# A change to a kernel

A Trainium2 kernel in Tile for eight cores. Each change is traced through the code before it is run; then its result is given, and at the end why.

## The inputs

From the reference program:

~~~python
D_MODEL = 1024
BATCH = 1
SEQ = 1024
DEPTH = 1
D_MIX = D_MODEL
RWKV_WIDTH = D_MIX // 2
RWKV_HEAD = 64
RWKV_HEADS = RWKV_WIDTH // RWKV_HEAD
GMLP_WIDTH = D_MIX - RWKV_WIDTH
GMLP_GROUPS = 8
GMLP_GROUP_DIM = GMLP_WIDTH // GMLP_GROUPS
CHUNK = 128
DECAY_LORA = 64
AAA_LORA = 64
GATE_LORA = 128
D_FF = 2816
RMS_EPS = 1e-6
GN_EPS = 64e-5
LN_EPS = 1e-5
FFN_RES_SCALE = 0.5
D_SHIFT = 3 * RWKV_WIDTH + DECAY_LORA + AAA_LORA + GATE_LORA
D_IN = D_SHIFT + 2 * GMLP_WIDTH
kernel_name = "hymba_rwkv7_gmlp_macaron"
_first_inputs = setup_float32
_narrow_inputs = setup_float32
~~~

The reference program's inputs, by name, type and shape, before any split over the cores:

~~~text
x: bfloat16 [1, 1024, 1024]
ffn1_norm: bfloat16 [1, 1024]
ffn1_w1: bfloat16 [1, 1024, 2816]
ffn1_w3: bfloat16 [1, 1024, 2816]
ffn1_w2: bfloat16 [1, 2816, 1024]
mix_norm: bfloat16 [1, 1024]
w_in: bfloat16 [1, 1024, 2816]
mu_shift: bfloat16 [1, 1792]
w0: bfloat16 [1, 512]
w_lora_up: bfloat16 [1, 64, 512]
a0: bfloat16 [1, 512]
a_lora_up: bfloat16 [1, 64, 512]
g_lora_up: bfloat16 [1, 128, 512]
k_k: bfloat16 [1, 512]
k_a: bfloat16 [1, 512]
r_k: bfloat16 [1, 8, 64]
gn_w: bfloat16 [1, 512]
gn_b: bfloat16 [1, 512]
sgu_ln_g: bfloat16 [1, 512]
sgu_ln_b: bfloat16 [1, 512]
sgu_w: bfloat16 [1, 8, 128, 128]
sgu_b: bfloat16 [1, 8, 128]
w_out: bfloat16 [1, 1024, 1024]
ffn2_norm: bfloat16 [1, 1024]
ffn2_w1: bfloat16 [1, 1024, 2816]
ffn2_w3: bfloat16 [1, 1024, 2816]
ffn2_w2: bfloat16 [1, 2816, 1024]
final_norm: bfloat16 [1024]
~~~

## The kernel

This version passes the check below. Parts that the changes do not touch are left out, as marked.

~~~python
from concourse import mybir
import concourse.bass as bass
import concourse.tile as tile
from concourse.replica_groups import get_cc_xor_peer_info
BF = mybir.dt.bfloat16
F32 = mybir.dt.float32
U16 = mybir.dt.uint16
ACT = mybir.ActivationFunctionType
ALU = mybir.AluOpType
AX = mybir.AxisListType.X
M8 = ("core_a", "core_b", "hbm")
GROUPS = [list(range(8))]
KAPPA = -0.6065306597126334
FT = ((0, 128), (128, 128), (256, 96))
def input_shard_spec():
    return {
        "ffn1_w1": (None, None, M8),
        "ffn1_w3": (None, None, M8),
        "ffn1_w2": (None, M8, None),
        "ffn2_w1": (None, None, M8),
        "ffn2_w3": (None, None, M8),
        "ffn2_w2": (None, M8, None),
        "w0": (None, M8),
        "w_lora_up": (None, None, M8),
        "a0": (None, M8),
        "a_lora_up": (None, None, M8),
        "g_lora_up": (None, None, M8),
        "k_k": (None, M8),
        "k_a": (None, M8),
        "r_k": (None, M8, None),
        "gn_w": (None, M8),
        "gn_b": (None, M8),
    }
def bc(ap, n):
    return ap.unsqueeze(1).broadcast_to([ap.shape[0], n, ap.shape[1]])
def bl(ap, n):
    return ap.unsqueeze(2).broadcast_to([ap.shape[0], ap.shape[1], n])
def kernel(tc, ins, outs):
# ... lines 39 to 45 stand in the diff
        ap = es.enter_context(tc.sbuf_pool(name="acts", bufs=1))
        pp = es.enter_context(tc.psum_pool(name="ps", bufs=8))
        def bank(dt=F32):
            return pp.tile([128, 512 if dt == F32 else 1024], dt, name="bank", tag="bank")
        SYNC = mybir.DependencyInfo(mybir.DependencyClass.Sync, mybir.DependencyReason.DATA)
        xin = ins["x"][0]
        n1c = cp.tile([128, 8], BF, name="n1c")
        with nc.allow_non_contiguous_dma(reason="small"):
            D.dma_start(out=n1c[:], in_=ins["ffn1_norm"][0].rearrange("(k p) -> p k", p=128))
        xrt = [ap.tile([128, 4, 1024], BF, name=f"xr{i}", tag=f"part{i}") for i in range(2)]
        xr = [xrt[i // 4][:, i % 4, :] for i in range(8)]
        for i in range(4):
            D.dma_start(out=xr[i], in_=xin[i * 128:(i + 1) * 128, :])
        def load_ffn(n, after=None):
            class Q:
                def dma_start(self, **k):
                    i = nc.sync.dma_start(**k)
                    if after is not None:
                        tc.add_manual_dep(i.ins, after, SYNC, reason="after the exchanges")
            D = Q()
            w1 = wp.tile([128, 8, 352], BF, name=f"w1_{n}", tag="w1")
            w3 = wp.tile([128, 8, 352], BF, name=f"w3_{n}", tag="w3")
            w2 = wp.tile([128, 3, 1024], BF, name=f"w2_{n}", tag="w2")
            s1 = ins[f"ffn{n}_w1"][0].rearrange("(k p) f -> p k f", p=128)
            s3 = ins[f"ffn{n}_w3"][0].rearrange("(k p) f -> p k f", p=128)
            cut = (0, 1, 2, 4, 6, 8) if n == 1 else (0, 8)
            for k0, k1 in zip(cut, cut[1:]):
                D.dma_start(out=w1[:, k0:k1, :], in_=s1[:, k0:k1, :])
                D.dma_start(out=w3[:, k0:k1, :], in_=s3[:, k0:k1, :])
            if n == 1:
                for i in range(4, 8):
                    D.dma_start(out=xr[i], in_=xin[i * 128:(i + 1) * 128, :])
            D.dma_start(out=w2[:, 0:2, :], in_=ins[f"ffn{n}_w2"][0][0:256, :].rearrange("(k p) f -> p k f", p=128))
            D.dma_start(out=w2[0:96, 2, :], in_=ins[f"ffn{n}_w2"][0][256:352, :])
            return w1, w3, w2
        f1 = load_ffn(1)
        xo = ap.tile([128, 1024], BF, name="xo")
        D.dma_start(out=xo[:], in_=xin[bass.ds(pid * 128, 128), :])
        winp = tc.sbuf_pool(name="winp", bufs=1)
# ... lines 85 to 87 left out
        gtmp = {(n, i): wpl.tile([128, 512], d, name=f"{n}{i}") for n, d in (("a1", F32), ("s1", BF), ("a3", BF)) for i in range(2)}
# ... lines 89 to 91 left out
        D.dma_start(out=mixg[:], in_=ins["mix_norm"][0:1, :].broadcast_to([128, 1024]))
        for a in range(0, 8, 2):
            D.dma_start(out=win[:, a:a + 2, :], in_=wsrc[:, a:a + 2, 0:1792])
        wba = wp.tile([128, 8, 672], BF, name="wba")
        hv = cp.tile([128, 10, 64], BF, name="hv")
        W0, A0, KK, KA, RK, GW, GB, MU = 0, 1, 2, 3, 4, 5, 6, 7
        for i, nm in enumerate(("w0", "a0", "k_k", "k_a", "r_k", "gn_w", "gn_b")):
            s = ins[nm][0] if nm == "r_k" else ins[nm]
            D.dma_start(out=hv[:, i, :], in_=s[0:1, :].broadcast_to([128, 64]))
        mus = ins["mu_shift"][0:1, 0:1536].rearrange("o (i h j) -> o i h j", i=3, h=8)
        for i in range(3):
            D.dma_start(out=hv[:, MU + i, :], in_=mus[:, i, bass.ds(pid, 1), :].rearrange("o h j -> o (h j)").broadcast_to([128, 64]))
        mul = cp.tile([128, 2], BF, name="mul")
        with nc.allow_non_contiguous_dma(reason="small"):
            D.dma_start(out=mul[:], in_=ins["mu_shift"][0, 1536:1792].rearrange("(k p) -> p k", p=128))
        wup = cp.tile([128, 128], BF, name="wup")
        G.memset(wup[:], 0.0)
        D.dma_start(out=wup[0:64, 0:64], in_=ins["w_lora_up"][0])
        D.dma_start(out=wup[64:128, 64:128], in_=ins["a_lora_up"][0])
        gup = cp.tile([128, 64], BF, name="gup")
        D.dma_start(out=gup[:], in_=ins["g_lora_up"][0])
        D.dma_start(out=wba[:], in_=wsrc[:, :, 1792:2464])
        wout = wp.tile([128, 8, 1024], BF, name="wout", tag="wout")
        n2g = cp.tile([128, 1024], BF, name="n2g")
        fng = cp.tile([128, 1024], BF, name="fng")
        def late_loads(after):
            for i in (D.dma_start(out=wout[:], in_=ins["w_out"][0].rearrange("(k p) f -> p k f", p=128)),
                      D.dma_start(out=n2g[:], in_=ins["ffn2_norm"][0:1, :].broadcast_to([128, 1024])),
                      D.dma_start(out=fng[:], in_=ins["final_norm"][:].unsqueeze(0).broadcast_to([128, 1024]))):
                tc.add_manual_dep(i.ins, after, SYNC, reason="after the exchanges")
        lng = cp.tile([128, 512], BF, name="lng")
        D.dma_start(out=lng[:], in_=ins["sgu_ln_g"][0:1, :].broadcast_to([128, 512]))
        lnb = cp.tile([128, 512], BF, name="lnb")
        D.dma_start(out=lnb[:], in_=ins["sgu_ln_b"][0:1, :].broadcast_to([128, 512]))
        wsg = ap.tile([128, 8, 128], BF, name="wsg")
        D.dma_start(out=wsg[:], in_=ins["sgu_w"][0].rearrange("g t s -> t g s"))
        sgb8 = cp.tile([8, 128], BF, name="sgb8")
        D.dma_start(out=sgb8[:], in_=ins["sgu_b"][0])
# ... lines 130 to 132 left out
        idn = cp.tile([128, 128], BF, name="idn")
        G.memset(idn[:], 0.0)
        sel(idn[:], [[-1, 128]], 1, 0, ALU.not_equal, 1.0)
        epsc = cp.tile([128, 4], F32, name="epsc")
        for i, e in enumerate((1e-6, 1e-5, 64e-5, 0.0)):
            V.memset(epsc[:, i:i + 1], e)
# ... lines 139 to 146 left out
        class Act:
            def _note(self, i):
                if acts["set"] is not None:
                    tc.add_manual_dep(i.ins, acts["set"], NOSYNC, reason="order")
                acts["prev"].append(i.ins.name)
                return i
            def activation(self, *a, **k):
                return self._note(nc.scalar.activation(*a, **k))
            def copy(self, *a, **k):
                return self._note(nc.scalar.copy(*a, **k))
            def mul(self, *a, **k):
                return self._note(nc.scalar.mul(*a, **k))
        S = Act()
        def act_set(name):
            p = nc.scalar.preload_act_table_set(name)
            for q in acts["prev"]:
                tc.add_manual_dep(p.ins, q, NOSYNC, reason="order")
            if not acts["prev"] and acts["set"] is not None:
                tc.add_manual_dep(p.ins, acts["set"], NOSYNC, reason="order")
            acts["prev"], acts["set"] = [], p.ins.name
        LNEXP, SILU, GELU = "natural_log_exp_and_others", "silu_and_others", "gelu_and_others"
        hT = [[ap.tile([128, 512], BF, name=f"hT{f}_{h}", tag=f"hT{f}_{h}") for h in range(2)] for f in range(3)]
        def up_wide(fw, rhs, th, mid=None):
            us = [(bank(), bank()) for _ in FT]
            for k in range(8):
                if mid is not None:
                    mid(k)
                for (fo, fn), u in zip(FT, us):
                    for w, o in ((fw[0], u[0]), (fw[1], u[1])):
                        T.matmul(o[0:fn, :], lhsT=w[:, k, fo:fo + fn], rhs=rhs(k, th), start=k == 0, stop=k == 7)
            return [(f, FT[f][1], th, us[f][0], us[f][1]) for f in range(3)]
        def up_one(fw, rhs, th, f):
            fo, fn = FT[f]
            u1, u3 = bank(), bank()
            for w, u in ((fw[0], u1), (fw[1], u3)):
                for k in range(8):
                    T.matmul(u[0:fn, :], lhsT=w[:, k, fo:fo + fn], rhs=rhs(k, th), start=k == 0, stop=k == 7)
            return f, fn, th, u1, u3
# ... lines 185 to 198 stand in the diff
                        for f, (fo, fn) in enumerate(FT):
                            T.matmul(ps[:, 0:cw], lhsT=hT[f][tt // 4][0:fn, (tt % 4) * 128:(tt % 4 + 1) * 128],
                                     rhs=w2[0:fn, f, co:co + cw], start=f == 0, stop=f == 2)
                        if tt % 2 == 0:
                            S.mul(part[q][:, tt, :], ps[:, 0:cw], 0.5)
                        else:
# ... lines 205 to 210 stand in the diff
            S.activation(rs[:], rs[:], ACT.Exp, scale=-0.5)
            return rs
        xT = [ap.tile([128, 8, 512], BF, name=f"xT{h}", tag=f"actT{h}") for h in range(2)]
        ones = cp.tile([128, 128], F32, name="ones")
        V.memset(ones[:], 1.0)
        def stage1(h, kss):
            for ks in kss:
                bs = {k2: bank(BF) for k2 in ks}
                for i in range(4):
                    for k2 in ks:
                        for kk in range(2):
                            T.transpose(bs[k2][:, kk * 512 + i * 128: kk * 512 + (i + 1) * 128], xr[h * 4 + i][:, (k2 * 2 + kk) * 128:(k2 * 2 + kk + 1) * 128], idn[:])
                for k2 in ks:
                    for kk in range(2):
                        V.tensor_scalar(xT[h][:, k2 * 2 + kk, :], bs[k2][:, kk * 512:(kk + 1) * 512], n1f[:, k2 * 2 + kk:k2 * 2 + kk + 1], None, ALU.mult)
        def stage1_sq(h):
            ss = ap.tile([128, 4], F32, name="ss", tag="ss", bufs=2)
            for i in range(4):
                jk = ap.tile([128, 1024], BF, name="junk", tag="junk", bufs=2)
                S.activation(jk[:], xr[h * 4 + i], ACT.Square, scale=1.0 / 32, accum_out=ss[:, i:i + 1])
            return rms_scale(ss[:], 4)
        def stage1b(h, rs):
            dg = dgt[0]
            for i in range(4):
                V.tensor_scalar(dg[:, i, :], idn[:], rs[:, i:i + 1], None, ALU.mult)
            b = bank()
            T.matmul(b[:], lhsT=ones[:], rhs=dg[:].rearrange("p a b -> p (a b)"), start=True, stop=True)
            V.tensor_copy(rsb[h][:], b[:])
        def gated1(f, fn, th, u1, u3):
            a1, s1, a3 = (gtmp[n, (f + th) % 2] for n in ("a1", "s1", "a3"))
            V.tensor_tensor(a1[0:fn, :], u1[0:fn, :], rsb[th][0:fn, :], ALU.mult)
            S.activation(s1[0:fn, :], a1[0:fn, :], ACT.Silu)
            V.tensor_tensor(a3[0:fn, :], u3[0:fn, :], rsb[th][0:fn, :], ALU.mult)
            V.tensor_tensor(hT[f][th][0:fn, :], a3[0:fn, :], s1[0:fn, :], ALU.mult)
        ET = mybir.EngineType
        r1 = lambda k, th: xT[th][:, k, :]
        with tc.manual_schedule(engines={ET.PE, ET.Activation, ET.DVE}):
            act_set(LNEXP)
            wz = bank()
            for i in range(7):
                T.matmul(wz[:], lhsT=zero[:, 0:128], rhs=zero[:], start=i == 0, stop=i == 6)
            stage1(0, ((0, 1, 2, 3),))
            s0 = stage1_sq(0)
            s1_ = stage1_sq(1)
            act_set(SILU)
            def mid(k):
                if k == 4:
                    stage1b(0, s0)
                if k == 5:
                    stage1(1, ((0, 1),))
                if k == 7:
                    stage1(1, ((2, 3),))
            us = up_wide(f1, r1, 0, mid)
            stage1b(1, s1_)
            pend = list(us)
            for f in range(3):
                gated1(*pend.pop(0))
                pend.append(up_one(f1, r1, 1, f))
            for u in pend:
# ... lines 270 to 276 stand in the diff
            cw = PIECES[q][1]
            rows = res + [recv[q][:, r, :] for r in range(8)]
            for i, rr_ in enumerate(rows):
                T.matmul(b[:, 0:cw], lhsT=idn[:], rhs=rr_, start=i == 0, stop=i == len(rows) - 1)
            return b
        def normed(src, pieces, gain, out, keep=None):
            ss = ap.tile([128, len(pieces)], F32, name="ss2", tag=f"ss2{len(pieces)}", bufs=2)
            xg = ap.tile([128, 1024], F32, name="xg", tag="xg")
            for q, (co, cw) in enumerate(pieces):
                jk = ap.tile([128, 1024], BF, name="junk", tag="junk", bufs=2)
                S.activation(jk[:, 0:cw], src[q], ACT.Square, scale=1.0 / 32, accum_out=ss[:, q:q + 1])
                V.tensor_tensor(xg[:, co:co + cw], src[q], gain[:, co:co + cw], ALU.mult)
            s1 = ap.tile([128, 1], F32, name="s1", tag="s1", bufs=2)
            V.tensor_reduce(s1[:], ss[:], AX, ALU.add)
            rs = rms_scale(s1[:], 1)
            if keep is not None:
                co, cw = pieces[-1]
                V.tensor_copy(keep[:, co:co + cw], src[-1])
            V.tensor_scalar(out[0], xg[:, 0:512], rs[:, 0:1], None, ALU.mult)
            S.activation(out[1], xg[:, 512:1024], ACT.Copy, scale=rs[:, 0:1])
            if keep is not None:
                for q, (co, cw) in enumerate(pieces[:-1]):
                    V.tensor_copy(keep[:, co:co + cw], src[q])
        def warm(n):
            b = bank()
            for i in range(n):
                T.matmul(b[:], lhsT=zero[:, 0:128], rhs=zero[:], start=i == 0, stop=i == n - 1)
        x1 = ap.tile([128, 1024], F32, name="x1", tag="x1")
        h2 = ap.tile([128, 1024], BF, name="h2", tag="h2")
        h2T = ap.tile([128, 8, 128], BF, name="h2T")
        def rms_late(get, pieces, gain, h, hT_, keep):
            n = len(pieces)
            ss = ap.tile([128, n], F32, name="ss2", tag=f"ss2{n}", bufs=2)
# ... lines 310 to 312 left out
            def gained(q):
                co, cw = pieces[q]
                V.tensor_tensor(h[:, co:co + cw], src[q], gain[:, co:co + cw], ALU.mult)
                jk = ap.tile([128, 1024], BF, name="junk", tag="junk", bufs=2)
                S.activation(jk[:, 0:cw], src[q], ACT.Square, scale=1.0 / 32, accum_out=ss[:, q:q + 1])
            def turned(q):
                co, cw = pieces[q]
                b = bank(BF)
                for k in range(co // 128, (co + cw) // 128):
                    T.transpose(b[:, k * 128 - co:(k + 1) * 128 - co], h[:, k * 128:(k + 1) * 128], idn[:])
                o, i = hT_[:, co // 128:(co + cw) // 128, :], b[:, 0:cw].rearrange("p (k t) -> p k t", t=128)
                V.tensor_copy(o, i) if q == last else S.copy(o, i)
# ... lines 325 to 331 left out
            s1 = ap.tile([128, 1], F32, name="s1", tag="s1", bufs=2)
            V.tensor_reduce(s1[:], ss[:], AX, ALU.add)
            rs = rms_scale(s1[:], 1)
            rp = ap.tile([128, 2], BF, name="rp", tag="rp", bufs=2)
            V.tensor_copy(rp[:, 0:1], rs[:])
            V.tensor_tensor(rp[:, 1:2], rs[:], rp[:, 0:1], ALU.subtract)
            def kept():
                for q, (co, cw) in enumerate(pieces):
                    V.tensor_copy(keep[:, co:co + cw], src[q])
            return rs, rp, kept
        with tc.manual_schedule(engines={ET.PE, ET.Activation, ET.DVE}):
            def x1b(q):
                co, cw = PIECES[q]
                return reduce_recv(q, [xo[:, co:co + cw]])[:, 0:cw]
            rs2, rp2, kept1 = rms_late(x1b, PIECES, mixg, h2, h2T, x1)
        def two_terms(x, name, after=None):
            hi = ap.tile([128, 1024], BF, name=f"{name}h", tag="xh")
            lo_ = ap.tile([128, 1024], BF, name=f"{name}l", tag="xl")
            i = G.tensor_copy(hi[:], x[:])
            if after is not None:
                tc.add_manual_dep(i.ins, after, SYNC, reason="after the exchanges")
            G.tensor_tensor(lo_[:], x[:], hi[:], ALU.subtract)
            return hi, lo_
# ... lines 355 to 367 left out
        G.tensor_tensor(l_in[:], c_in[:], half[:], ALU.subtract)
        l_ex = cp.tile([128, 128], BF, name="l_ex")
        G.tensor_tensor(l_ex[:], c_ex[:], half[:], ALU.subtract)
        hones = cp.tile([128, 2], BF, name="hones")
        G.tensor_copy(hones[:, 0:1], half[:, 0:1])
        G.tensor_tensor(hones[:, 1:2], onesr[:, 0:1], half[:, 0:1], ALU.subtract)
# ... lines 374 to 408 left out
        G.tensor_scalar(muc[:], muf[:], -1.0, 1.0, ALU.mult, ALU.add)
        for j in range(2):
            G.tensor_scalar(dmu[:, j, :], idn[:], muf[:, j:j + 1], None, ALU.mult)
            G.tensor_scalar(dmi[:, j, :], idn[:], muc[:, j:j + 1], None, ALU.mult)
        for i, mm_ in enumerate((muc, muf)):
            G.tensor_scalar(aup[64:128, i, :], wup[64:128, 64:128], mm_[64:128, 0:1], None, ALU.mult)
        wsT = cp.tile([128, 8, 128], BF, name="wsT")
        def spatial():
            wsb = bank(BF)
            for g in range(8):
                T.transpose(wsb[:, g * 128:(g + 1) * 128], wsg[:, g, :], idn[:])
            S.copy(wsT[:].rearrange("p g t -> p (g t)"), wsb[:])
# ... lines 421 to 424 left out
        def to_T(src, nk, name):
            dst = ap.tile([128, nk, 128], BF, name=name)
            h = nk // 2
            for e in range(2):
                b = bank(BF)
                for k in range(h):
                    T.transpose(b[:, k * 128:(k + 1) * 128], src[:, (e * h + k) * 128:(e * h + k + 1) * 128], idn[:])
                o, i = dst[:, e * h:(e + 1) * h, :], b[:, 0:h * 128].rearrange("p (k t) -> p k t", k=h)
                S.copy(o, i) if e else V.tensor_copy(o, i)
            return dst
        def proj(c0, b=None, k0=0, k1=8, gm=False):
            b = b if b is not None else bank()
            for k in range(k0, k1):
# ... lines 438 to 447 left out
        for z in (zall[0][:], zall[1][:, 0:4, :]):
            tc.add_manual_dep(G.memset(z.bitcast(F32), 0.0).ins, mark["cast"], SYNC, reason="after the sends")
        for i in range(4):
            G.tensor_copy(zall[1][:, 4 + i, :].rearrange("p (c t) -> p c t", c=4), bc(idn[:], 4))
# ... lines 452 to 466 left out
        def m4(m, b):
            return m[:].unsqueeze(1).broadcast_to([128, 4, 64 // b, b])
        class St:
            pass
        R = [St(), St()]
        for g in range(2):
            R[g].g, R[g].c0 = g, 4 * g
        r0, r1 = R
        A = St()
        def ex_bcast(cc, q, out, in_, **kw):
            inc = cc.remote_dma_broadcast_einops(out, in_, remote_sem=cc.sems[q], **kw)
            cc.wait_inc(cc.sems[q], inc, acquire=[out])
        def proj_ev(i, b, eng):
            if eng:
                S.activation(f3(prkv[:, i]), b[:], ACT.Copy, scale=rs2[:, 0:1])
            else:
                V.tensor_scalar(f3(prkv[:, i]), b[:], rs2[:, 0:1], None, ALU.mult)
        def gate_mm(g):
            R[g].gb = bank()
            T.matmul(R[g].gb[:], lhsT=dmi[:, 1, :], rhs=rl[1][:, 1 + g * 512:1 + (g + 1) * 512], start=True, stop=False)
            T.matmul(R[g].gb[:], lhsT=dmu[:, 1, :], rhs=rl[1][:, g * 512:(g + 1) * 512], start=False, stop=True)
        def gate_th(g):
            R[g].sg = t([128, 512], BF, "sg")
            S.activation(R[g].sg[:], R[g].gb[:], ACT.Tanh, scale=0.5)
        def gate_up():
            A.Lg = bank()
            T.matmul(A.Lg[:], lhsT=onesr[:], rhs=guph[:].unsqueeze(1).broadcast_to([128, 8, 64]), start=True, stop=False)
            for c in range(8):
                T.matmul(A.Lg[:, c * 64:(c + 1) * 64], lhsT=R[c // 4].sg[:, (c % 4) * 128:(c % 4 + 1) * 128], rhs=guph[:], start=False, stop=c == 7)
        def gate_out():
            A.gt = t8(BF, "gt")
            S.copy(f3(A.gt[:]), A.Lg[:])
            A.gw = t8(BF, "gw")
            G.tensor_tensor(A.gw[:], A.gt[:], hvb(GW), ALU.mult)
        def decay_lora(g):
# ... lines 502 to 504 left out
            R[g].thp = ap.tile([128, 512], BF, name="thp", tag=f"hT0_{g}")
            S.activation(R[g].thp[0:64, :], b[0:64, :], ACT.Tanh)
        def rate():
            b = bank()
            T.matmul(b[:], lhsT=onesr[64:65, :], rhs=hv[64:65, A0:A0 + 1, :].broadcast_to([1, 8, 64]), start=True, stop=False)
            for c in range(8):
                for i, o in enumerate((1, 0)):
                    T.matmul(b[:, c * 64:(c + 1) * 64], lhsT=rl[0][64:128, c * 128 + o:c * 128 + o + 128], rhs=aup[64:128, i, :], start=False, stop=c == 7 and i == 1)
            A.tha = ap.tile([128, 8, 64], F32, name="tha", tag="junk", bufs=2)
            S.activation(f3(A.tha[:]), b[:], ACT.Tanh, scale=0.5)
        def decay():
            b = bank()
            T.matmul(b[:], lhsT=onesr[0:1, :], rhs=hv[0:1, W0:W0 + 1, :].broadcast_to([1, 8, 64]), start=True, stop=False)
            for c in range(8):
                T.matmul(b[:, c * 64:(c + 1) * 64], lhsT=R[c // 4].thp[0:64, (c % 4) * 128:(c % 4 + 1) * 128], rhs=wup[0:64, 0:64], start=False, stop=c == 7)
            A.thw = ap.tile([128, 8, 64], F32, name="thw", tag="junk", bufs=2)
            S.activation(f3(A.thw[:]), b[:], ACT.Tanh, scale=0.5)
        def sig_w():
            A.sig = ap.tile([128, 8, 64], BF, name="sig", tag="hT2_0")
            V.tensor_scalar(A.sig[:], A.thw[:], 0.5, 0.5, ALU.mult, ALU.add)
        def neg_a():
            A.na = ap.tile([128, 8, 64], BF, name="na", tag="hT2_1")
            V.tensor_scalar(A.na[:], A.tha[:], -0.5, -0.5, ALU.mult, ALU.add)
# ... lines 528 to 530 left out
        def shift(i, eng=1):
            b = bank()
            T.matmul(b[:], lhsT=idn[:], rhs=f3(rr[:, i]), start=True, stop=False)
            T.matmul(b[:], lhsT=dsh[:], rhs=f3(A.pm[:, i]), start=False, stop=False)
            T.matmul(b[:, 64:512], lhsT=esh[:], rhs=f3(A.pm[:, i, 0:7, :]), start=False, stop=True)
            S.copy(f3(A.rkv[:, i]), b[:]) if eng else V.tensor_copy(f3(A.rkv[:, i]), b[:])
            A.x[i] = A.rkv[:, i]
        def t(shape, dt, name, bufs=2):
            return rw.tile(shape, dt, name=name, tag=name, bufs=bufs)
        def t8(dt, name):
            return t([128, 8, 64], dt, name, 1)
        def key_dir():
            V.tensor_tensor(A.nkk[:], A.x[1], hvb(KK), ALU.mult)
            S.activation(A.sq[:], A.nkk[:], ACT.Square)
        def key_sum():
            V.tensor_reduce(A.ss[:], A.sq[:], AX, ALU.add)
            V.tensor_scalar(A.ss[:], A.ss[:], 1e-24, None, ALU.max)
        def key_rs():
            S.activation(A.ss[:], A.ss[:], ACT.Ln, scale=float(2 ** 20))
            S.activation(A.ss[:], A.ss[:], ACT.Exp, scale=-0.5, bias=lnc[:, 0:1])
# ... lines 551 to 555 left out
        def exps():
            ep = ap.tile([128, 4, 8, 64], BF, name="ep", tag="xg")
            A.eR, A.eI, A.eA, A.nkn = (ep[:, i] for i in range(4))
            S.activation(f3(A.eR), A.Lr[:], ACT.Exp, scale=KAPPA)
            S.activation(f3(A.eI), A.Lr[:], ACT.Exp, scale=-KAPPA)
            S.activation(f3(A.eA), A.La[:], ACT.Exp, scale=KAPPA)
# ... lines 562 to 566 left out
        def exps2():
            A.eC = t8(BF, "eC")
            S.activation(f3(A.eC[:]), A.Lc[:], ACT.Exp, scale=KAPPA)
            S.activation(f3(emd[:]), A.em[0:64, 0:16], ACT.Exp, scale=KAPPA)
        def k2_t1():
            A.t1 = ap.tile([128, 8, 64], F32, name="t1", tag="gv")
            kb = ap.tile([128, 2, 8, 64], BF, name="kb", tag="h2")
            A.k2, A.b_ = kb[:, 0], kb[:, 1]
            V.scalar_tensor_tensor(A.t1[:], A.tha[:], -1.0, hvb(KA), ALU.add, ALU.mult)
        def k2_mul():
            V.scalar_tensor_tensor(A.k2, A.t1[:], 1.0, A.x[1], ALU.add, ALU.mult)
        def a_dir():
            V.tensor_tensor(A.nkn, A.nkk[:], bl(A.ss[:], 64), ALU.mult)
# ... lines 580 to 587 left out
        def pair_T(d):
# ... lines 589 to 591 left out
            for x, b, o in ((A.bt[:], b2, 0), (A.rhs[:, 0], b1, 0), (A.rt[:], b1, 1), (A.kt[:], b2, 1)):
                for q in range(2):
                    T.transpose(b[:, (q * 2 + o) * 128:(q * 2 + o + 1) * 128], x[:, d.c0 + 2 * q:d.c0 + 2 * q + 2, :], idn[:])
            S.copy(d.AR[:].rearrange("p q i t -> p (q i t)"), b1[:, 0:512])
            V.tensor_copy(d.BK[:].rearrange("p q i t -> p (q i t)"), b2[:, 0:512])
        def pair_M(d):
# ... lines 598 to 601 left out
            for e in range(2):
# ... lines 603 to 609 left out
                S.copy(MN1e[:, :, e, 0, :], m[:, 0:256].rearrange("p (c t) -> p c t", c=2))
                V.copy_predicated(left(d.Tm.rearrange("p (q e) t -> p q e t", e=2)[:, :, e, :], 1, 0), lev[1][:].unsqueeze(1).broadcast_to([128, 2, 64, 1]).bitcast(U16),
# ... lines 612 to 614 left out
        def pair_N(d, which, i, o, msk):
            out = []
            for e in range(2):
# ... lines 618 to 626 left out
                out.append((mm, ev))
            return out
        def u2_in(d):
# ... lines 630 to 632 left out
            S.copy(A.rhs[:, 1, d.c0:d.c0 + 4], v4(b[:, 0:256]))
        def pool_a():
# ... lines 635 to 641 left out
            G.tensor_tensor(A.dD[:], bc(idn[0:64, 0:64], 8), bl(emd[:, :, 1], 64), ALU.mult)
        def bonus():
            bs_ = t([128, 8], F32, "bns", 1)
            V.tensor_reduce(bs_[:], A.rk[:], AX, ALU.add)
            gb = t8(F32, "gb")
            G.tensor_tensor(gb[:], A.x[2], bl(bs_[:], 64), ALU.mult)
            G.tensor_tensor(gb[:], gb[:], hvb(GB), ALU.add)
# ... lines 649 to 653 left out
        def level(li, pe=(), dve=(), act=()):
            b = LV[li]
            dve = list(dve)
            yt, yb, zp = {}, {}, {}
            for d in R:
# ... lines 659 to 663 left out
            for d in R:
                if b < 64:
                    yt[d.g] = bank()
                    T.matmul(yt[d.g][:, 0:256], lhsT=idn[:], rhs=left(d.Tm, b, 0), start=True, stop=False)
                yb[d.g] = bank()
                if d.g == 1 and b < 64:
                    T.matmul(yb[1][:, 0:256], lhsT=idn[:], rhs=left(d.TT, b, 1), start=True, stop=False)
                V.tensor_tensor(left(zslot[li * 2 + d.g], b, 0), zp[d.g][:, 0:256].rearrange("p (c n b) -> p c n b", c=4, b=b), m4(lev[b], b), ALU.mult)
            if b < 64:
                for d in R:
# ... lines 674 to 676 left out
                    S.copy(left(d.Tm, b, 0), yt[d.g][:, 0:256].rearrange("p (c n b) -> p c n b", c=4, b=b))
            if dve:
                dve.pop(0)()
            for d in R:
# ... lines 681 to 685 left out
                if on_dve:
                    V.tensor_tensor(o, i, o, ALU.add)
                else:
                    S.copy(o, i)
# ... lines 690 to 693 left out
        def wu(d):
            d.WU = t([128, 4, 2, 64], BF, "WU")
            for h in range(2):
# ... lines 697 to 700 left out
                S.copy(o, i) if h else V.tensor_copy(o, i)
        def states_in(d):
# ... lines 703 to 713 left out
            V.tensor_tensor(d.PT[:], v4(b1[0:64, 0:256]), A.dD[:, d.c0:d.c0 + 4], ALU.add)
        def out_g(d):
            d.GT = t([64, 4, 128], BF, "GT")
            b2 = bank()
            for c in range(4):
                T.matmul(b2[0:64, c * 128:(c + 1) * 128], lhsT=d.WU[:, c, 0, :], rhs=d.MN1[:, c, 1, :], start=True, stop=False)
                T.matmul(b2[0:64, c * 128:(c + 1) * 128], lhsT=A.rt[:, d.c0 + c, :], rhs=idn[:], start=False, stop=True)
            S.copy(d.GT[:], b2[0:64, :].rearrange("p (c t) -> p c t", c=4))
# ... lines 722 to 728 left out
        X = {}
        def step(n):
            d, c = R[(n - 1) // 4], (n - 1) % 4
# ... lines 732 to 734 left out
            else:
                xb = bank()
                T.matmul(xb[0:64, 0:64], lhsT=d.PT[:, c, :], rhs=X[n - 1][:], start=True, stop=True)
                V.scalar_tensor_tensor(X[n][:], xb[0:64, 0:64], emd[:, n, 0:1], d.Q[:, c, :], ALU.mult, ALU.add)
        def out_mm(n):
            d, c = R[n // 4], n % 4
            T.matmul((d.yb if c < 3 else d.y3)[:, c * 64:(c + 1) * 64], lhsT=d.GT[:, c, :], rhs=X[n][:], start=False, stop=c == 3 or (d.g == 1 and c == 2))
        def gn_stats(d, q0, q1):
# ... lines 743 to 749 left out
            S.activation(d.grs[:, q0:q1], d.gmv[:, q0:q1, 1], ACT.Ln, bias=epsc[:, 2:3])
            S.activation(d.grs[:, q0:q1], d.grs[:, q0:q1], ACT.Exp, scale=-0.5)
        def gn_rest(d, q0, q1, E):
            a, b = d.c0 + q0, d.c0 + q1
            yc = d.yc[:, q0:q1]
            V.tensor_tensor(yc, v4(d.yb[:, 0:256])[:, q0:q1], bl(d.gmv[:, q0:q1, 0], 64), ALU.subtract)
            E.tensor_tensor(yc, yc, A.gw[:, a:b], ALU.mult)
            E.tensor_tensor(yc, yc, bl(d.grs[:, q0:q1], 64), ALU.mult)
            E.tensor_tensor(yall[:, a:b, :], yc, A.gb[:, a:b], ALU.add)
        def gn_sub(d, q):
            V.scalar_tensor_tensor(d.yc[:, q, :], (d.yb if q < 3 else d.y3)[:, q * 64:(q + 1) * 64], d.gmv[:, q, 0:1], A.gw[:, d.c0 + q], ALU.subtract, ALU.mult)
        def gn_add(d, q0, q1):
            for q in range(q0, q1):
                V.scalar_tensor_tensor(yall[:, d.c0 + q, :], d.yc[:, q, :], d.grs[:, q:q + 1], A.gb[:, d.c0 + q], ALU.mult, ALU.add)
# ... lines 764 to 769 left out
        A.ss = ap.tile([128, 8], F32, name="kss")
        with tc.collective(replica_groups=GROUPS, shared_outs=[rlv[0], rlv[1], rr[:, 0], rr[:, 1], rr[:, 2]], sems=5) as cc, \
                tc.manual_schedule(engines={ET.PE, ET.Activation, ET.DVE}):
# ... lines 773 to 777 left out
            def lora_ev(j, b):
                V.tensor_tensor(lor[:, j, :], b[:, 0:128], rsx[:], ALU.mult)
                ex_bcast(cc, j, rlv[j], lor[:, j, :], repeat="R p f -> S p R f")
            a2a = dict(rearrange="R p S f -> S p R f")
            act_set(GELU)
# ... lines 783 to 785 left out
            for i in range(2):
                T.matmul(rb[:, 0:128], lhsT=rp2[:, i:i + 1].broadcast_to([128, 128]), rhs=idn[:], start=i == 0, stop=i == 1)
# ... lines 788 to 792 left out
            ex_bcast(cc, 2, rr[:, 1], prkv[:, 1], **a2a)
# ... lines 794 to 800 left out
            ex_bcast(cc, 3, rr[:, 0], prkv[:, 0], **a2a)
# ... lines 802 to 806 left out
            act_set(LNEXP)
            lora_b = lora(1)
            winbox.__exit__(None, None, None)
            rw = es.enter_context(tc.sbuf_pool(name="rw", bufs=2, reuse_waits="tile"))
# ... lines 811 to 820 left out
            ex_bcast(cc, 4, rr[:, 2], prkv[:, 2], **a2a)
# ... lines 822 to 826 left out
            def pv(k0, k1):
                if k0 == 0:
                    bv["b"] = bank()
                for k in range(k0, k1):
# ... lines 831 to 843 left out
            act_set(GELU)
# ... lines 845 to 847 left out
            def ln_sq():
                V.tensor_scalar(lst[:, 1:2], lst[:, 0:1], -1.0 / 512, None, ALU.mult)
                ljk = ap.tile([128, 512], BF, name="ljk", tag="s2", bufs=2)
                S.activation(ljk[:], gv[:], ACT.Square, bias=lst[:, 1:2], accum_out=lst[:, 2:3])
            level(0, [], [], [lambda: S.activation(gu[:], bu[:], ACT.Gelu, scale=rs2[:, 0:1])])
            shift_pm(2)
            late_loads(A.mark)
            x1h, x1l = two_terms(x1, "x1", A.mark)
            level(1, [N2A[0][0]], [N2A[0][1]], [lambda: S.activation(gv[:], bv["b"][:], ACT.Gelu, scale=rs2[:, 0:1], accum_out=lst[:, 0:1])])
# ... lines 857 to 869 left out
            act_set(LNEXP)
            S.activation(lst[:, 3:4], lst[:, 2:3], ACT.Ln, scale=1.0 / 512, bias=epsc[:, 1:2])
            S.activation(lst[:, 3:4], lst[:, 3:4], ACT.Exp, scale=-0.5)
# ... lines 873 to 875 left out
            V.tensor_scalar(gv[:], gv[:], lst[:, 1:2], lst[:, 3:4], ALU.add, ALU.mult)
            G.tensor_tensor(gv[:], gv[:], lng[:], ALU.mult)
            vn = ap.tile([128, 512], BF, name="vn")
            G.tensor_tensor(vn[:], gv[:], lnb[:], ALU.add)
# ... lines 880 to 886 left out
            x2b = [bank(), bank()]
            fill = []
            for q, xx in enumerate((x1h, x1l)):
                for dh in range(2):
                    fill.append((x2b[dh][:], idn[:], xx[:, dh * 512:(dh + 1) * 512], q == 0))
            def filler(n):
                for _ in range(n):
                    o, l, r, st = fill.pop(0)
# ... lines 895 to 916 left out
            yg = ap.tile([128, 512], BF, name="yg")
            out_in(r1)
            out_mm(4)
            out_mm(5)
            out_mm(6)
            step(7)
            V.tensor_tensor(yg[:, 0:256], b[:, 0:256], gu[:, 0:256], ALU.mult)
            out_mm(7)
            gn_stats(r1, 0, 3)
            gn_stats(r1, 3, 4)
            V.tensor_tensor(yg[:, 256:512], b[:, 256:512], gu[:, 256:512], ALU.mult)
            for q in range(4):
                gn_sub(r1, q)
            ygT = ap.tile([128, 4, 128], BF, name="ygT")
            for e in range(2):
                bt_ = bank(BF)
                for k in range(2):
                    T.transpose(bt_[:, k * 128:(k + 1) * 128], yg[:, (e * 2 + k) * 128:(e * 2 + k + 1) * 128], idn[:])
                S.copy(ygT[:, e * 2:e * 2 + 2, :], bt_[:, 0:256].rearrange("p (k t) -> p k t", k=2))
                filler(2)
            gn_add(r1, 0, 4)
            for dh in range(2):
                for k in range(4):
                    fill.append((x2b[dh][:], ygT[:, k, :], wout[:, 4 + k, dh * 512:(dh + 1) * 512], False))
            filler(8)
        yr = ap.tile([128, 8, 64], BF, name="yr")
# ... lines 943 to 1003 stand in the diff
~~~

## The check

Each version is built for the chip and then run in the instruction-level simulator with its race detector on. The run must end, and the outputs must be finite and agree with the reference within bounds. A version can fail by a data race, a semaphore race, a deadlock, NaN or inf, wrong values, a read of memory that it has not written, or a refusal by the build. The simulator fills memory that was never written with NaN and refuses most reads of bytes that still belong to an earlier tile. Tile gives a tile its slot at its first write; tiles of one tag take their slots in the order in which the code first writes them, while other ready work may be reordered; a deadlock over slots is found when the kernel is built.

## Change 1, to the kernel above

~~~diff
--- before.py
+++ after.py
@@ -39,7 +39,7 @@
     nc = tc.nc
     V, S, G, T, D = nc.vector, nc.scalar, nc.gpsimd, nc.tensor, nc.sync
     pid = D.partition_id()
-    from contextlib import ExitStack
+    from contextlib import ExitStack, contextmanager
     with ExitStack() as es:
         cp = es.enter_context(tc.sbuf_pool(name="const", bufs=1))
         wp = es.enter_context(tc.sbuf_pool(name="wts", bufs=1))
@@ -185,14 +185,15 @@
         PIECES = ((0, 512), (512, 256), (768, 256))
         recv = []
         mark = {}
-        def ffn_down_rs(w2):
+        @contextmanager
+        def ffn_down_rs(w2, more=(), nmore=0):
             def views(nm):
                 t0 = ap.tile([128, 8, 512], BF, name=f"{nm}0", tag={"rc": "actT0", "pt": "part0"}[nm])
                 t1 = ap.tile([128, 2, 8, 256], BF, name=f"{nm}1", tag={"rc": "actT1", "pt": "part1"}[nm])
                 return [t0[:], t1[:, 0], t1[:, 1]]
             recv[:] = views("rc")
             part = views("pt")
-            with tc.collective(replica_groups=GROUPS, shared_outs=recv, sems=3) as cc:
+            with tc.collective(replica_groups=GROUPS, shared_outs=recv + list(more), sems=3 + nmore) as cc:
                 for q, (co, cw) in enumerate(PIECES):
                     for tt in range(8):
                         ps = bank()
@@ -205,6 +206,7 @@
                             mark["cast"] = V.tensor_scalar(part[q][:, tt, :], ps[:, 0:cw], 0.5, None, ALU.mult).ins.name
                     inc = cc.remote_dma_broadcast_einops(recv[q], part[q], remote_sem=cc.sems[q], rearrange="R p S f -> S p R f")
                     cc.wait_inc(cc.sems[q], inc, acquire=[recv[q]])
+                yield cc
         def rms_scale(ss, n):
             rs = ap.tile([128, n], F32, name="rs", tag=f"rs{n}", bufs=2)
             S.activation(rs[:], ss, ACT.Ln, bias=epsc[:, 0:1])
@@ -270,7 +272,8 @@
                 gated1(*u)
         wbb = wp.tile([128, 8, 352], BF, name="wbb", tag="w1")
         D.dma_start(out=wbb[:], in_=wsrc[:, :, 2464:2816])
-        ffn_down_rs(f1[2])
+        with ffn_down_rs(f1[2]):
+            pass
         act_set(LNEXP)
         def reduce_recv(q, res):
             b = bank()
@@ -943,61 +946,115 @@
         with tc.collective(replica_groups=GROUPS, shared_outs=[yr[:]], sems=1) as cc:
             inc = cc.remote_dma_broadcast_einops(yr[:], yall[:], remote_sem=cc.sems[0], rearrange="R p S f -> S p R f")
             cc.wait_inc(cc.sems[0], inc, acquire=[yr[:]])
-        with tc.manual_schedule(engines={ET.PE, ET.Activation, ET.DVE}):
-            warm(4)
-            yrT = to_T(yr[:].rearrange("p h j -> p (h j)"), 4, "yrT")
-            for dh in range(2):
-                for k in range(4):
-                    T.matmul(x2b[dh][:], lhsT=yrT[:, k, :], rhs=wout[:, k, dh * 512:(dh + 1) * 512], start=False, stop=k == 3)
-            x2 = ap.tile([128, 1024], F32, name="x2", tag="x1")
-            h3 = ap.tile([128, 1024], BF, name="h3", tag="h2")
-            H2 = ((0, 512), (512, 512))
-            normed([x2b[0][:], x2b[1][:]], H2, n2g, [h3[:, 0:512], h3[:, 512:1024]], x2)
-            warm(5)
-            h3T = to_T(h3, 8, "h3T")
-            warm(5)
-        x2h, x2l = two_terms(x2, "x2")
-        act_set(SILU)
+        act_set(LNEXP)
         hat = [ap.tile([128, 2, 8, 256], BF, name=f"ha{i}", tag=f"actT{i}") for i in range(2)]
         ha = [hat[i // 2][:, i % 2] for i in range(4)]
-        with tc.collective(replica_groups=GROUPS, shared_outs=ha, sems=4) as cc:
-            for i in range(4):
-                inc = cc.remote_dma_broadcast_einops(ha[i], h3T[:, i * 2:(i + 1) * 2, :].rearrange("p k t -> p (k t)"), remote_sem=cc.sems[i], repeat="R p f -> S p R f")
-                cc.wait_inc(cc.sems[i], inc, acquire=[ha[i]])
-        def gated2(f, fn, th, u1, u3):
-            a1 = ap.tile([128, 512], BF, name="s2", tag="s2", bufs=2)
-            S.activation(a1[0:fn, :], u1[0:fn, :], ACT.Silu)
-            V.tensor_tensor(hT[f][th][0:fn, :], u3[0:fn, :], a1[0:fn, :], ALU.mult)
+        rsa = ap.tile([128, 8, 2], BF, name="rsa")
+        x2 = ap.tile([128, 1024], F32, name="x2", tag="x1")
+        h3 = ap.tile([128, 1024], BF, name="h3", tag="h2")
+        h3T = ap.tile([128, 8, 128], BF, name="h3T")
+        rp3 = ap.tile([128, 2], BF, name="rp3")
+        with tc.collective(replica_groups=GROUPS, shared_outs=ha + [rsa[:]], sems=5) as cc, \
+                tc.manual_schedule(engines={ET.PE, ET.Activation, ET.DVE}):
+            yrT = to_T(yr[:].rearrange("p h j -> p (h j)"), 4, "yrT")
+            ss = ap.tile([128, 2], F32, name="ss3")
+            def out_half(dh, k0, k1):
+                for k in range(k0, k1):
+                    T.matmul(x2b[dh][:], lhsT=yrT[:, k, :], rhs=wout[:, k, dh * 512:(dh + 1) * 512], start=False, stop=k == 3)
+            def gain3(i):
+                V.tensor_tensor(h3[:, i * 256:(i + 1) * 256], x2b[i // 2][:, (i % 2) * 256:(i % 2 + 1) * 256], n2g[:, i * 256:(i + 1) * 256], ALU.mult)
+            def turn3(i):
+                b = bank(BF)
+                for k in range(2):
+                    T.transpose(b[:, k * 128:(k + 1) * 128], h3[:, (i * 2 + k) * 128:(i * 2 + k + 1) * 128], idn[:])
+                S.copy(h3T[:, i * 2:i * 2 + 2, :], b[:, 0:256].rearrange("p (k t) -> p k t", k=2))
+                ex_bcast(cc, i, ha[i], h3T[:, i * 2:(i + 1) * 2, :].rearrange("p k t -> p (k t)"), repeat="R p f -> S p R f")
+            def sq3(dh):
+                jk = ap.tile([128, 1024], BF, name="junk", tag="junk", bufs=2)
+                S.activation(jk[:, 0:512], x2b[dh][:], ACT.Square, scale=1.0 / 32, accum_out=ss[:, dh:dh + 1])
+            out_half(0, 0, 4)
+            gain3(0)
+            gain3(1)
+            out_half(1, 0, 2)
+            turn3(0)
+            out_half(1, 2, 4)
+            turn3(1)
+            gain3(2)
+            gain3(3)
+            sq3(0)
+            turn3(2)
+            turn3(3)
+            sq3(1)
+            s1 = ap.tile([128, 1], F32, name="s1", tag="s1", bufs=2)
+            V.tensor_copy(x2[:, 0:512], x2b[0][:])
+            V.tensor_reduce(s1[:], ss[:], AX, ALU.add)
+            rs3 = rms_scale(s1[:], 1)
+            V.tensor_copy(rp3[:, 0:1], rs3[:])
+            V.tensor_tensor(rp3[:, 1:2], rs3[:], rp3[:, 0:1], ALU.subtract)
+            ex_bcast(cc, 4, rsa[:], rp3[:], repeat="R p f -> S p R f")
+            act_set(SILU)
+            V.tensor_copy(x2[:, 512:1024], x2b[1][:])
+            warm(10)
+        x2h, x2l = two_terms(x2, "x2")
         f2 = load_ffn(2, A.mark)
-        obt = wp.tile([128, 2, 8, 512], BF, name="oa", tag="wout")
-        for i in range(2):
-            G.memset(obt[:, i].bitcast(F32), 0.0)
+        obt = wp.tile([128, 8, 1024], BF, name="oa", tag="wout")
+        oss = ap.tile([128, 8, 1], F32, name="oss")
+        G.memset(obt[:].bitcast(F32), 0.0)
+        G.memset(oss[:], 0.0)
         r2 = lambda k, th: ha[k // 2][:, th * 4:(th + 1) * 4, (k % 2) * 128:(k % 2 + 1) * 128]
         hT = [[ap.tile([128, 512], BF, name=f"hT{f}_{h}", tag=f"hT{f}_{h}") for h in range(2)] for f in range(3)]
-        for u in up_wide(f2, r2, 0):
-            gated2(*u)
-        for f in range(3):
-            gated2(*up_one(f2, r2, 1, f))
-        ffn_down_rs(f2[2])
-        act_set(LNEXP)
-        x3p = [reduce_recv(q, [x2h[:, co:co + cw], x2l[:, co:co + cw]])[:, 0:cw] for q, (co, cw) in enumerate(PIECES)]
+        rsb2 = ap.tile([128, 2, 512], F32, name="rsb2", tag="xg")
+        def scales(th):
+            b = bank()
+            for r in range(4):
+                for i in range(2):
+                    T.matmul(b[:, r * 128:(r + 1) * 128], lhsT=rsa[:, th * 4 + r, i:i + 1].broadcast_to([128, 128]), rhs=idn[:], start=r == 0 and i == 0, stop=r == 3 and i == 1)
+            V.tensor_copy(rsb2[:, th, :], b[:])
+        def gated2(f, fn, th, u1, u3):
+            a1 = ap.tile([128, 512], F32, name="a2", tag="junk", bufs=2)
+            m = ap.tile([128, 512], BF, name="s2", tag="s2", bufs=2)
+            V.tensor_tensor(a1[0:fn, :], u1[0:fn, :], rsb2[0:fn, th, :], ALU.mult)
+            S.activation(a1[0:fn, :], a1[0:fn, :], ACT.Silu)
+            V.tensor_tensor(m[0:fn, :], a1[0:fn, :], rsb2[0:fn, th, :], ALU.mult)
+            V.tensor_tensor(hT[f][th][0:fn, :], u3[0:fn, :], m[0:fn, :], ALU.mult)
+        def mid2(k):
+            if k == 7:
+                scales(0)
+                scales(1)
+        with tc.manual_schedule(engines={ET.PE, ET.Activation, ET.DVE}):
+            pend = up_wide(f2, r2, 0, mid2)
+            for f in range(3):
+                gated2(*pend.pop(0))
+                pend.append(up_one(f2, r2, 1, f))
+            for u in pend:
+                gated2(*u)
         of = ap.tile([128, 1024], BF, name="of")
-        normed(x3p, PIECES, fng, [of[:, 0:512], of[:, 512:1024]])
-        NO = 4
-        wo = 1024 // NO
-        oa = [obt[:].rearrange("p a b c -> p (a b c)")[:, i * 8 * wo:(i + 1) * 8 * wo].rearrange("p (r f) -> p r f", r=8) for i in range(NO)]
-        with tc.collective(replica_groups=GROUPS, shared_outs=oa, sems=NO) as cc:
+        s1 = ap.tile([128, 1], F32, name="s1f")
+        ss = ap.tile([128, 3], F32, name="ssf")
+        with ffn_down_rs(f2[2], [obt[:], oss[:]], 4) as cc:
+            act_set(LNEXP)
+            for q, (co, cw) in enumerate(PIECES):
+                b = reduce_recv(q, [x2h[:, co:co + cw], x2l[:, co:co + cw]])
+                V.tensor_tensor(of[:, co:co + cw], b[:, 0:cw], fng[:, co:co + cw], ALU.mult)
+                jk = ap.tile([128, 1024], BF, name="junk", tag="junk", bufs=2)
+                S.activation(jk[:, 0:cw], b[:, 0:cw], ACT.Square, scale=1.0 / 32, accum_out=ss[:, q:q + 1])
+            V.tensor_reduce(s1[:], ss[:], AX, ALU.add)
+            sends = [(obt[:, :, co:co + cw], of[:, co:co + cw]) for co, cw in PIECES] + [(oss[:], s1[:])]
             for arm in tc.SwitchCoreId([ET.Pool], n=128):
                 me = arm.logical % 8
                 to = get_cc_xor_peer_info(arm.logical, me, node_id_4=arm.node_id_4)
-                for i in range(NO):
-                    cc.remote_dma(oa[i][:, me, :], of[:, i * wo:(i + 1) * wo], remote_sem=cc.sems[i], pid=to.peer_pid, routing_id=to.peer_routing_id, dma_engine_mask=to.peer_dma_mask)
+                for i, (o, x_) in enumerate(sends):
+                    cc.remote_dma(o[:, me, :], x_, remote_sem=cc.sems[3 + i], pid=to.peer_pid, routing_id=to.peer_routing_id, dma_engine_mask=to.peer_dma_mask)
                 if me == 0:
-                    for i in range(NO):
+                    for i, (o, x_) in enumerate(sends):
                         inc = sum(bin(get_cc_xor_peer_info(arm.logical + r, r, node_id_4=arm.node_id_4).peer_dma_mask).count("1") for r in range(8))
-                        cc.wait_inc(cc.sems[i], inc, acquire=[oa[i]])
+                        cc.wait_inc(cc.sems[3 + i], inc, acquire=[o])
                 else:
                     cc.wait_entry_barrier(synchronizes=[])
-        ov = outs[0][0].rearrange("(r p) d -> p r d", p=128)
-        for i in range(NO):
-            D.dma_start(out=ov[:, :, i * wo:(i + 1) * wo], in_=oa[i])
+        rs8 = ap.tile([128, 8], F32, name="rs8")
+        S.activation(rs8[:], oss[:].rearrange("p r o -> p (r o)"), ACT.Ln, bias=epsc[:, 0:1])
+        S.activation(rs8[:], rs8[:], ACT.Exp, scale=-0.5)
+        ov = outs[0][0].rearrange("(r p) d -> r p d", p=128)
+        for r in range(8):
+            V.tensor_scalar(obt[:, r, :], obt[:, r, :], rs8[:, r:r + 1], None, ALU.mult)
+            D.dma_start(out=ov[r], in_=obt[:, r, :])
~~~

### Trace

1. Hunks in order.
 a. The import gains `contextmanager`.
 b. `ffn_down_rs` becomes a generator with `more` and `nmore`; `shared_outs=recv + list(more)`, `sems=3 + nmore`, and `yield cc` inside the collective.
 c. The first call becomes `with ffn_down_rs(f1[2]): pass`.
 d. After the `yr` collective: `act_set(LNEXP)`, then one collective on `ha + [rsa[:]]` with 5 semaphores, holding output projection, gain, transposes, sends and norm statistics. `h3` is now sent before the rms scale; the scale travels as `rp3` into `rsa`.
 e. `obt` becomes `[128, 8, 1024]` on tag `wout`; `oss` is new; both are zeroed on Pool.
 f. `scales`, the new `gated2`, `mid2`, and `rsb2` on tag `xg`.
 g. The final sends move inside the second `ffn_down_rs`, semaphores 3 to 6; the final scale is applied after the gather.

2. The generator. Does the first use change? `more=()` gives `recv + []` and `sems=3`; the body yields after the q loop, at the level of the `for`, and `pass` resumes it to close the collective. It is the old sequence. In the second use `hT` is read from the enclosing scope, and the rebinding `hT = [[ap.tile(...` stands before the call, so the new tiles are used.

3. Out-projection and PSUM. `x2b[0]` and `x2b[1]` were opened by `fill` (q == 0 starts, later entries False). `out_half(0, 0, 4)` ends with stop at k=3; `out_half(1, 0, 2)` gives k=0,1 and `out_half(1, 2, 4)` gives k=2,3 with stop. All of k is covered once per half. `turn3(0)` transposes between them go to their own `bank(BF)`, so their clearing of written-bits touches another bank. Closed.

4. Two engines on a bank. `gain3(0)` on DVE, `sq3(0)` on ACT and `V.tensor_copy(x2[:, 0:512], x2b[0][:])` all read `x2b[0]`. The Trainium skill on PSUM counts read against read as a collision. These are accesses to one tile from two engines, which Tile serializes by bank. In queue order: DVE gain 0,1,2,3, then copy; ACT copy(to_T), copy, copy, Square 0, copy, copy, Square 1. Every cross edge points forward in program order, so no cycle. `gain3(2)` waits for k=3 of half 1 on PE, which stands before `turn3(1)` on PE and reads `yrT` and `wout`. No cycle there either.

5. Sends of `h3T`. For i=0: `h3[:, 0:256]` is two transposes to `h3T[:, 0:2, :]`, sent as [128, 256] to `ha[0]` [128, 8, 256]. For i=3: `h3[:, 768:1024]`, `h3T[:, 6:8, :]`, `ha[3]`. Semaphores 0 to 3, then `rp3` [128, 2] to `rsa` [128, 8, 2] on 4: five, equal to `sems=5`. `rp3` is filled by two DVE writes before `ex_bcast(cc, 4, ...)`. `ex_bcast` acquires each output, so the readers are ordered after arrival.

6. Norm algebra. `ss` has columns 0 and 1 from `sq3`; scale 1/32 squared over 1024 gives the mean. `rms_scale` then uses Ln and Exp while LNEXP is set; `act_set(SILU)` follows. `rp3` holds a bf16 head and its residue. `scales(th)`: out[m, n] = sum over k of rsa[k] times idn[k, n], so row n of rank th*4+r lands in column r*128+n on every partition. `r2` gives `ha[k // 2][:, th*4:(th+1)*4, ...]`, free order rank then token: the same columns. `gated2` forms silu(u1·rs)·rs·u3, which is the gated product with rs in both arms. Correct.

7. `scales` start flags: start only at r=0, i=0. At r=1, i=0 the matmul writes columns 128:256, whose bits that start cleared across the 2 KiB bank, so it overwrites; i=1 then adds. At r=3, i=1 stop. This is the first idiom that the PSUM page of the Trainium skill calls working.

8. Bank count in `up_wide(f2, r2, 0, mid2)`: six banks first written at k=0; at k=7 `scales(0)` and `scales(1)` take two more: eight, the pool. `x2b` must be gone: its last readers are the two `x2` copies, issued earlier on DVE and independent of `up_wide`. The bank of `warm(10)` has no reader and is released after its writes. `up_one` for f=0 needs two: `scales` frees them on the two `rsb2` copies, which stand before `gated2` on DVE. No slot cycle.

9. Tags and sizes. `rsb2` is 2·512·4 = 4096 bytes, as `xg` and `ep`. `a2` is 512·4 = 2048, as `junk` at 1024·2. `s2` is 512 bf16, the size of `ljk`. `obt` is 8·1024·2 = 16384, as `wout`. New small tiles add a few hundred bytes; no sum is needed. `obt`'s memset waits for `wout`'s last reader, `out_half(1, 2, 4)`.

10. Operands. `u1` times `rsb2`, and `u3` times `m`, have one PSUM input each. `two_terms(x2, ...)` on Pool reads SBUF only. Both halves of `x2` are copied inside the block before it. `rsb2[0:fn, th, :]` starts at partition 0 like its partners.

11. Final block. `reduce_recv` reads `recv[q]` inside the open collective: is it ordered? `cc.wait_inc(cc.sems[q], inc, acquire=[recv[q]])` precedes the yield and acquires exactly that view; `scales`' predecessors read `rr` inside a collective in the same form. Rows: hi, lo, eight parts. `of` takes x3·fng, and `ss[:, q]` gets three partial squares summed into `s1`.

12. Final sends: four entries, three pieces plus `s1`; `cc.sems[3 + i]` is 3 to 6, `sems=3 + 4` = 7. For me=0, 3 and 7 the XOR target is core 0, slot `me`; shapes [128, 512], [128, 256], [128, 256], [128, 1] match `o[:, me, :]`. Core 0 waits each semaphore for eight ranks' masks; no two sends share one. The targets were zeroed by Pool before entry, and `obt[:]`, `oss[:]` are among the shared outputs. The acquires are slices of `obt[:]` rather than the listed views; how the builder treats that is not printed. Likewise `wait_entry_barrier` after three waits in the same collective: nothing printed says it consumes anything.

13. Are cores 1 to 7 finite? `oss` is 0 there, so Ln(0 + 1e-6) and Exp(-0.5·that) give about 1000, times zeroed `obt` = 0. Without the `oss` memset this would be a read of memory that was never written; `G.memset(oss[:], 0.0)` closes it. On core 0, `rs8[:, r]` belongs to rank r, and `obt[:, r, :]` holds rank r's rows, stored to `ov[r]`. LNEXP is still active. The bf16 rounding of `of` before the scale and again after costs about one extra rounding.

14. Small transfers: 4 bytes per partition into adjacent slots of `rsa` and `oss` from several cores. The Trainium skill says DMA below 512 B does read-modify-write, with no word on neighbouring writers being lost for plain copies; existing `rr` pieces are 128 bytes. This remains a residual doubt, not a finding.

15. Weighing: no certain fault. The remaining doubts are slice acquires on `obt`, the merged collective's barrier, and tiny remote writes. The riskiest new access is the read of `obt` and `oss` after the merged collective, closed by `cc.wait_inc(cc.sems[3 + i], inc, acquire=[o])` on core 0 and by the memsets elsewhere. The forecast is a pass; if it fails, an ordering fault in that merged collective is likeliest.

Verdict before the run: it passes the check (chance of passing: 75 in 100).

### Result

The version passed the check.

## Why change 1 passed

A near version produced NaN or inf:

~~~text
concourse.bass_interp.WorkerFailure: Worker process crashed during simulation: 4 (exit code 1)
Worker 4 raised bass_rust.NonfiniteError: s1f_1917 has 1 nan elements, 0.390625%
~~~

From that version to this one:

~~~diff
--- before.py
+++ after.py
@@ -999,5 +999,5 @@
         f2 = load_ffn(2, A.mark)
         obt = wp.tile([128, 8, 1024], BF, name="oa", tag="wout")
-        oss = ap.tile([128, 8, 2], BF, name="oss")
+        oss = ap.tile([128, 8, 1], F32, name="oss")
         G.memset(obt[:].bitcast(F32), 0.0)
         G.memset(oss[:], 0.0)
@@ -1040,5 +1040,5 @@
                 S.activation(jk[:, 0:cw], b[:, 0:cw], ACT.Square, scale=1.0 / 32, accum_out=ss[:, q:q + 1])
             V.tensor_reduce(s1[:], ss[:], AX, ALU.add)
-            sends = [(obt[:, :, co:co + cw], of[:, co:co + cw]) for co, cw in PIECES] + [(oss[:], s1[:].bitcast(BF))]
+            sends = [(obt[:, :, co:co + cw], of[:, co:co + cw]) for co, cw in PIECES] + [(oss[:], s1[:])]
             for arm in tc.SwitchCoreId([ET.Pool], n=128):
                 me = arm.logical % 8
@@ -1053,5 +1053,5 @@
                     cc.wait_entry_barrier(synchronizes=[])
         rs8 = ap.tile([128, 8], F32, name="rs8")
-        S.activation(rs8[:], oss[:].bitcast(F32).rearrange("p r o -> p (r o)"), ACT.Ln, bias=epsc[:, 0:1])
+        S.activation(rs8[:], oss[:].rearrange("p r o -> p (r o)"), ACT.Ln, bias=epsc[:, 0:1])
         S.activation(rs8[:], rs8[:], ACT.Exp, scale=-0.5)
         ov = outs[0][0].rearrange("(r p) d -> r p d", p=128)
~~~

The easiest place to break is the last send, where the norm statistic leaves each core in the same collective as the pieces of `of`. `s1` is an fp32 sum of squares, and this version sends it as fp32: `(oss[:], s1[:])` into `oss = ap.tile([128, 8, 1], F32, name="oss")`.

The near version sent `s1[:].bitcast(BF)` into a bf16 `oss`. The message names `s1f`, the source tile, with one NaN at 0.390625%. That is 1 of 256, and 256 is 128 partitions times two bf16 halves; an fp32 view has only 128 elements. The low half of an fp32 word is mantissa bits, and some values make it a bf16 NaN pattern though the sum is finite. The deciding rule comes from the message: the simulator's finite check judges an operand in the dtype of its view. That the copy would have moved the same bytes on a chip is likely, and not run.

On the receiving side, cores 1 to 7 read only zeros from `G.memset(oss[:], 0.0)`, so Ln takes 1e-6. On core 0 `acquire=[o]` orders the later reads of `oss` and `obt` behind the arrivals; `cc.wait_inc` itself holds no engine.

The trace in hindsight. The forecast was right. Step 13 decided most of it: zeroed `oss`, Ln of 1e-6, a factor of about 1000 times zero. Step 12 is false in "Core 0 waits each semaphore" and in "three waits": these calls declare counts and execute nothing, and later accesses of the acquired slices wait. The same step matched `[128, 1]` shapes but never asked in which dtype `s1` is read, the point on which the near version failed. Step 11 leaned partly on `rr` being read in the same form, with some of those lines left out. The pass settles the slice acquires and the merged barrier for the simulator. The small neighbouring writes of step 14 stay not run on a chip.

To carry over. When a change sends an fp32 value between cores, check the dtype of both views: a bf16 bitcast exposes mantissa bits that this simulator can report as NaN although the value is finite.
